# A change to a kernel

A Trainium2 kernel in raw Bass. Each change is traced through the code before it is run; then its result is given, and at the end why.

## The inputs

From the reference program:

~~~python
D_MODEL = 1024
BATCH = 1
SEQ = 256
DEPTH = 1
GRID_W = 64
N_DIFF_HEADS = 4
DIFF_HEAD_DIM = 64
DIFF_V_DIM = 2 * DIFF_HEAD_DIM
ROPE_THETA = 500000.0
ROPE_DIM = DIFF_HEAD_DIM // 4
Q_BLOCK = 128
N_NA_HEADS = 8
NA_HEAD_DIM = 64
NA_KR_MAX = 8
NA_KC = 16
A_QK_W = N_DIFF_HEADS * 2 * DIFF_HEAD_DIM
A_V_W = N_DIFF_HEADS * DIFF_V_DIM
B_W = N_NA_HEADS * NA_HEAD_DIM
IN_W = 2 * A_QK_W + A_V_W + 3 * B_W + 2 * D_MODEL
PEER_HEADS = 8
PEER_N_KEYS = 128
PEER_N_EXPERTS = PEER_N_KEYS * PEER_N_KEYS
PEER_QUERY_DIM = 256
PEER_TOPK = 16
PEER_TOKEN_BLOCK = 128
EPS = 1e-6
kernel_name = "hybrid_diffattn_natten_peer_block"
_drawn_inputs = setup_inputs
def setup_inputs(seed: int = 0) -> dict:
    key = jax.random.key(seed)
    ks = jax.random.split(key, 20)
    f32 = jnp.float32
    nrm = lambda k, shape, scale: jax.random.normal(k, shape, f32) * scale
    return {
        "x": nrm(ks[0], (BATCH, SEQ, D_MODEL), 1.0),
        "w_in": nrm(ks[1], (DEPTH, D_MODEL, IN_W), D_MODEL ** -0.5),
        "w_proj_a": nrm(ks[2], (DEPTH, A_V_W, D_MODEL), A_V_W ** -0.5),
        "w_proj_b": nrm(ks[3], (DEPTH, B_W, D_MODEL), B_W ** -0.5),
        "w_out": nrm(ks[4], (DEPTH, D_MODEL, D_MODEL), D_MODEL ** -0.5),
        "norm_mix": 1.0 + nrm(ks[5], (DEPTH, D_MODEL), 0.02),
        "norm_ffn": 1.0 + nrm(ks[6], (DEPTH, D_MODEL), 0.02),
        "norm_final": 1.0 + nrm(ks[7], (D_MODEL,), 0.02),
        "lambda_q1": nrm(ks[8], (DEPTH, DIFF_HEAD_DIM), 0.1),
        "lambda_k1": nrm(ks[9], (DEPTH, DIFF_HEAD_DIM), 0.1),
        "lambda_q2": nrm(ks[10], (DEPTH, DIFF_HEAD_DIM), 0.1),
        "lambda_k2": nrm(ks[11], (DEPTH, DIFF_HEAD_DIM), 0.1),
        "diff_subln": 1.0 + nrm(ks[12], (DEPTH, DIFF_V_DIM), 0.02),
        "na_rpb": nrm(ks[13], (DEPTH, N_NA_HEADS, 2 * NA_KR_MAX - 1, 2 * NA_KC - 1), 0.1),
        "peer_w_query": nrm(ks[14], (DEPTH, D_MODEL, PEER_HEADS * PEER_QUERY_DIM), D_MODEL ** -0.5),
        "peer_sub_keys": nrm(ks[15], (DEPTH, PEER_HEADS, 2, PEER_N_KEYS, PEER_QUERY_DIM // 2), (PEER_QUERY_DIM // 2) ** -0.5),
        "peer_u": nrm(ks[16], (DEPTH, PEER_N_EXPERTS, D_MODEL), D_MODEL ** -0.5),
        "peer_v": nrm(ks[17], (DEPTH, PEER_N_EXPERTS, D_MODEL), 0.5),
    }
def setup_inputs(seed=0):
    import zlib
    import numpy as np
    out = dict(_drawn_inputs(seed))
    spreads = {}
    factors = {'norm_final': 2.866, 'lambda_k1': 4.413, 'lambda_q2': 4.713}
    for name, (base, spread) in spreads.items():
        noise = np.random.default_rng([zlib.crc32(name.encode()), seed]).standard_normal(out[name].shape)
        drawn = base * np.exp(spread * noise) if base else spread * noise
        out[name] = __import__('jax').numpy.asarray(drawn.astype(out[name].dtype))
    for name, factor in factors.items():
        out[name] = (out[name] * factor).astype(out[name].dtype)
    return out
~~~

## The kernel

This version passes the check below. Parts that the changes do not touch are left out, as marked.

~~~python
from contextlib import ExitStack
import numpy as np
import concourse.bass as bass
from concourse import mybir
F32 = mybir.dt.float32
F32R = mybir.dt.float32r
BF16 = mybir.dt.bfloat16
U32 = mybir.dt.uint32
ALU = mybir.AluOpType
ACT = mybir.ActivationFunctionType
AX_X = mybir.AxisListType.X
P = 128
T = 256
TB = T // P
D = 1024
C = D // P
DH = 64
HA = 4
HB = 8
GRID_W, KC, KR_MAX = 64, 16, 8
ROWS = T // GRID_W
PH, NK, TOPK = 8, 128, 16
HP = PH * 2
EPS = 1e-6
LAM_INIT = 0.8 - 0.6 * float(np.exp(-0.0))
SCALE = DH ** -0.5
SINK = -3.0e38
MASKED = -1.0e30
T_QA, T_KA, T_VA = 0, HA, 2 * HA
T_QB = 3 * HA
T_KB, T_VB = T_QB + 4, T_QB + 8
T_GATE = T_QB + 12
T_PROJ = T_GATE + 16
T_OUT = T_PROJ + C
T_QUERY = T_OUT + C
T_U = T_QUERY + HP
NE_TILES = NK
T_V = T_U + NE_TILES
T_END = T_V + NE_TILES
RAW = 4
RING = 4
LEAD = 3
UNITS_A, UNITS_B = 8, 8
SLOT_A, SLOT_B = T_QB, T_GATE
G_FIRST = 60
GTOK = 4
G_STEPS = T // GTOK
# ... lines 48 to 54 stand in the diff
def unit_slot(n):
    return SLOT_A + n if n < UNITS_A else SLOT_B + n - UNITS_A
def units_at(slot, lag):
    return [n for n in range(UNITS_A + UNITS_B) if unit_slot(n) + lag == slot]
def token_pair(t):
    return T_VA <= t < T_QB or T_VB <= t < T_GATE
def bank_of(t):
    return (t // 2) % 2 if token_pair(t) else t % 2
# ... lines 63 to 71 stand in the diff
            return top.enter_context(nc.psum_tensor(name, shape, F32))
        def sem(name):
            return top.enter_context(nc.semaphore(name))
        def sbs(stack, name, shape, dt=F32):
            return stack.enter_context(nc.sbuf_tensor(name, shape, dt))
        raw = [sbs(top, f"raw{s}", [P, C, P]) for s in range(RAW)]
        whis = sbs(top, "whis", [P, RING, C, P], F32R)
        wlos = sbs(top, "wlos", [P, RING, C, P], F32R)
        whi = [whis[:, s] for s in range(RING)]
        wlo = [wlos[:, s] for s in range(RING)]
        with ExitStack() as front:
            cst = sbs(front, "cst", [P, N_CONST])
            col = sbs(front, "col", [P, 2 * C + 1])
            xT = sbs(front, "xT", [P, C, T])
            rstd = sbs(front, "rstd", [P, T])
            ones = sbs(front, "ones", [P, P])
            with ExitStack() as mixer:
                qkT = sbs(mixer, "qkT", [P, 16, T])
                gates = sbs(mixer, "gates", [P, 16, T])
                vtok = sbs(mixer, "vtok", [P, TB, 8, P])
                biasm = sbs(mixer, "biasm", [P, TB, HB, T])
                prob = sbs(mixer, "prob", [P, 2, 2, T])
                dif = sbs(mixer, "dif", [P, 2, T])
                probT = sbs(mixer, "probT", [P, 2, 2 * T])
                rtmp = sbs(mixer, "rtmp", [P, 2, T])
# ... lines 97 to 108 stand in the diff
                keysT = sbs(router, "keysT", [P, HP, NK])
                sc = sbs(router, "sc", [P, TB, HP, NK])
# ... lines 111 to 121 left out
                route = sbs(router, "route", [P, TB, 3, PH, TOPK])
                gsum = sbs(router, "gsum", [P, 2, PH])
                h1tok = sbs(router, "h1tok", [P, TB, D])
        G = sbs(top, "G", [P, NK, T])
        mx = sbs(top, "mx", [P, 16, 2])
        nmx = sbs(top, "nmx", [P, 16, 2])
        zs = sbs(top, "zs", [P, 16, 2])
        rz = sbs(top, "rz", [P, 16, 2])
# ... lines 130 to 137 stand in the diff
            routeT = sbs(uphase, "routeT", [P, 3, T])
            onehot = [sbs(uphase, f"onehot{s}", [P, 2, GTOK, P]) for s in range(2)]
# ... lines 140 to 152 left out
        pO = [psum("pO0", [P, 512]), psum("pO1", [P, 512])]
        pSS = psum("pSS", [P, 2, 512])
        pS = [pSS[:, 0, :], pSS[:, 1, :]]
        pT = [psum("pT0", [P, 512]), psum("pT1", [P, 512])]
        pM = [psum("pM0", [P, 512]), psum("pM1", [P, 512])]
        acc = [[pT[0], pT[1]], [pM[0], pM[1]]]
        raw_landed = [sem(f"raw_landed{s}") for s in range(RAW)]
        x_landed = [sem("x_landed0"), sem("x_landed1")]
        gains_landed = sem("gains_landed")
        const_landed = sem("const_landed")
        ones_ready = sem("ones_ready")
        squares_dve = sem("squares_dve")
# ... lines 165 to 167 left out
        lo_ready = sem("lo_ready")
        tile_done = sem("tile_done")
# ... lines 170 to 176 stand in the diff
        root = sem("root")
        normed = sem("normed")
        norm_hi = sem("norm_hi")
# ... lines 180 to 186 stand in the diff
        scores_done = sem("scores_done")
        scores_taken = sem("scores_taken")
# ... lines 189 to 205 left out
        h1_turned = sem("h1_turned")
        h1_taken = sem("h1_taken")
# ... lines 208 to 228 left out
        fin_ms = sem("fin_ms")
        fin_root = sem("fin_root")
# ... lines 231 to 251 stand in the diff
            for t in range(RAW, 2 * RAW):
                load(t, t % RAW, stream[t])
            sp.dma_start(biasm[:], bias).then_inc(bias_landed, 16)
# ... lines 255 to 261 stand in the diff
                    load(g * RAW + s, s, stream[bass.ds(g * RAW + s, 1)])
            sp.wait_ge(h1_taken, 4)
            sp.dma_start(h1_dram, h1tok[:]).then_inc(h1_stored, 16)
            with sp.Fori(T_U // RAW, T_V // RAW) as g:
                for s in range(RAW):
# ... lines 267 to 289 left out
            for b in range(TB):
                sp.wait_ge(out_ready, b + 1)
                sp.dma_start(out[:, b, :], htok[:, b, :]).then_inc(out_stored, 16)
            sp.wait_ge(out_stored, 16 * TB)
        @block.gpsimd
        def _(pool):
            pool.memset(ones[:], 1.0).then_inc(ones_ready, 1)
            def low(t, s):
                pool.wait_ge(hi_ready, t + 1)
                pool.tensor_tensor(wlo[s], raw[s][:], whi[s].bitcast(F32), ALU.subtract).then_inc(lo_ready, 1)
# ... lines 300 to 306 stand in the diff
                view = bview[:, part // ROWS, (part % ROWS) * HB:(part % ROWS + 1) * HB, :]
                pool.tensor_tensor(view, view, mask, ALU.add).then_inc(bias_masked, 1)
                low(2 * RING + part, part % RING)
            with pool.Fori(4, T_V // RING) as g:
                for s in range(RING):
                    low(g * RING + s, s)
            with pool.Fori(T_V // RING, T_END // RING) as g:
                for s in range(RING):
                    pool.wait_ge(hi_ready, g * RING + s + 1)
                    pool.tensor_tensor(wlo[s][:, 0:C // 2, :], raw[s][:, 0:C // 2, :], whi[s][:, 0:C // 2, :].bitcast(F32),
                                       ALU.subtract).then_inc(lo_ready, 1)
        @block.scalar
# ... lines 319 to 327 stand in the diff
                return t // RAW + 1 + max(0, t // RAW - T_V // RAW)
# ... lines 329 to 351 stand in the diff
                        v = k - 1 - T_VA if k < T_QB else k - 1 - T_VB + HA
                        act.activation(vtok[:, :, v:v + 2, :], pO[bank_of(k)][:].rearrange("p (b v n) -> p b v n", b=TB, v=2),
                                       ACT.Copy).then_inc(evac_act, 2)
                elif k >= T_VA:
                    act.wait_ge(tile_done, k + 1)
                    src = pO[bank_of(k)][:, 0:T]
                    if k >= T_GATE:
                        act.activation(gates[:, k - T_GATE, :], src, ACT.Tanh, scale=0.5).then_inc(evac_act, 1)
                    else:
                        act.activation(qkT[:, k - T_QB + 8, :], src, ACT.Copy).then_inc(evac_act, 1)
                for n in units_at(k, 0):
# ... lines 363 to 368 left out
                    for m in range(2):
                        src, scale = (pS[m][:, 0:T], SCALE) if n < UNITS_A else (prob[:, n % 2, m, :], 1.0)
# ... lines 371 to 375 left out
                if k in (T_GATE, T_GATE + 1, T_PROJ - 3, T_PROJ - 2):
# ... lines 377 to 379 left out
                    act.activation(yhi[:, half * HA:(half + 1) * HA, b * P:(b + 1) * P], yf[:], ACT.Copy).then_inc(y_hi, 1)
            for k in range(T_PROJ, T_QUERY):
                hi_at(k + LEAD)
                if k < T_OUT:
                    j = k - T_PROJ
                    act.wait_ge(m_full, j + 1)
# ... lines 386 to 401 stand in the diff
                if turns is not None:
                    act.wait_ge(a_stored[s2], turns)
                act.activation(ast[s2][:], pO[s2][:, 0:T], ACT.Gelu).then_inc(evac_act, 1)
# ... lines 405 to 411 stand in the diff
                act.wait_ge(key_scores, n + 1)
                b, q4 = n // 4, n % 4
                act.activation(sc[:, b, q4 * 4:(q4 + 1) * 4, :], pS[n % 2].rearrange("p (h k) -> p h k", h=4), ACT.Copy).then_inc(sbank_taken, 1)
                gelu(T_U + i, i, i % 2, None if i < 2 else 16 * (i // 2))
                store(i, i % 2, base + i + 1)
# ... lines 417 to 456 left out
            for b in range(TB):
# ... lines 458 to 460 left out
                act.activation(fsq[:], htok[:, b, :], ACT.Square, accum_out=fin[:, b:b + 1]).then_inc(fin_sum, 1)
# ... lines 462 to 465 left out
        def _(dve):
            order = [0]
            def link(ins):
# ... lines 469 to 502 stand in the diff
                dve.wait_ge(probs_turned, n + 1)
                w = T if n < UNITS_A else 2 * T
                dve.tensor_copy(probT[:, n % 2, 0:w], pT[n % 2][:, 0:w]).then_inc(turned_taken, 1)
            def take_pv(n):
                dve.wait_ge(pv_done, n + 1)
                if n < UNITS_A:
                    h, b = n % HA, n // HA
                    dve.tensor_copy(oA[:, b, h, :], pM[n % 2][:, 0:P]).then_inc(pv_taken, 1)
# ... lines 511 to 515 left out
            def y_parts(j):
# ... lines 517 to 520 left out
                src = pT[j % 2][:].rearrange("p (h t) -> p h t", h=HA)
                if half == 0:
                    dve.tensor_scalar(yf[:], src, lam[:, 6:7], None, ALU.mult).then_inc(y_full, 1)
                else:
                    dve.tensor_copy(yf[:], src).then_inc(y_full, 1)
                dve.wait_ge(y_full, j + 1)
                dve.wait_ge(y_hi, j + 1)
                at = (slice(None), slice(half * HA, (half + 1) * HA), slice(b * P, (b + 1) * P))
                dve.tensor_tensor(ylo[at], yf[:], yhi[at].bitcast(F32), ALU.subtract).then_inc(y_lo, 1)
# ... lines 530 to 542 stand in the diff
                        link(dve.reciprocal(rz[:, n, :], zs[:, n, :]))
                        link(dve.tensor_tensor(rz[:, n, 1:2], rz[:, n, 1:2], lam[:, 5:6], ALU.mult))
                        if n >= 2:
                            dve.wait_ge(probs_turned, n - 1)
                        link(dve.tensor_scalar(rtmp[:, 0, :], prob[:, n % 2, 1, :], rz[:, n, 1:2], None, ALU.mult))
                        dve.scalar_tensor_tensor(dif[:, n % 2, :], prob[:, n % 2, 0, :], rz[:, n, 0:1], rtmp[:, 0, :],
                                                 ALU.mult, ALU.add).then_inc(dif_ready, 1)
# ... lines 550 to 552 left out
                for n in units_at(k, 0):
# ... lines 554 to 557 left out
                    else:
# ... lines 559 to 563 left out
                        dve.scalar_tensor_tensor(prob[:, n % 2, :, :], pSS[:, :, 0:T], SCALE,
                                                 biasm[:, b, 2 * h:2 * h + 2, :], ALU.mult, ALU.add).then_inc(scores_taken, 1)
                        dve.wait_ge(scores_taken, n - UNITS_A + 1)
                        link(dve.tensor_reduce(mx[:, n, :], prob[:, n % 2, :, :], AX_X, ALU.max))
                        dve.tensor_scalar(nmx[:, n, :], mx[:, n, :], -1.0, None, ALU.mult).then_inc(max_ready, 1)
                for n in units_at(k, 2):
                    take_turned(n)
                for n in units_at(k, 3):
                    take_pv(n)
# ... lines 573 to 579 stand in the diff
                    dve.wait_ge(ya_root, 1)
                    link(dve.reciprocal(ssA[:, 1, :], ssA[:, 0, :]))
                    dve.tensor_tensor(flat, flat, ssA[:, 1, :].unsqueeze(2).to_broadcast([P, TB * HA, P]), ALU.mult).then_inc(y_ready, 1)
# ... lines 583 to 586 left out
            for k in range(T_PROJ, T_OUT):
# ... lines 588 to 592 left out
                dve.scalar_tensor_tensor(mtmp[:, 1, :], gates[:, C + j, :], 1.0, pO[k % 2][:, T:2 * T], ALU.add, ALU.mult).then_inc(evac_dve, 1)
                dve.wait_ge(evac_dve, evac_engine(k)[1])
                dve.tensor_tensor(mfull[:, j % 2, :], mtmp[:, 0, :], mtmp[:, 1, :], ALU.add).then_inc(m_full, 1)
                dve.wait_ge(m_full, j + 1)
                dve.wait_ge(m_hi, j + 1)
                dve.tensor_tensor(mlo[:, j, :], mfull[:, j % 2, :], mhi[:, j, :].bitcast(F32), ALU.subtract).then_inc(m_lo, 1)
                dve.wait_ge(m_lo, j + 1)
            for k in range(T_OUT, T_QUERY):
# ... lines 601 to 613 stand in the diff
                link(dve.match_replace(work, vals[:, 0:8], src, SINK))
                link(dve.max(vals[:, 8:16], work))
                link(dve.max_index(idx[:, 8:16], vals[:, 8:16], work))
            for b in range(TB):
# ... lines 618 to 623 left out
                for h in range(PH):
                    ins = dve.tensor_tensor(cand[:, h, :].rearrange("p (x y) -> p x y", x=TOPK),
# ... lines 626 to 634 left out
                for q in range(2):
                    link(dve.tensor_tensor(eq[:], pick_f[:, q].rearrange("p h k -> p (h k)").unsqueeze(2).to_broadcast([P, PH * TOPK, TOPK]),
                                           K("iota16").unsqueeze(1).to_broadcast([P, PH * TOPK, TOPK]), ALU.is_equal))
                    for h in range(PH):
                        e3 = eq[:, h * TOPK:(h + 1) * TOPK, :]
                        ins = dve.tensor_tensor(e3, e3, top_f[:, b, 2 * h + q, :].unsqueeze(1).to_broadcast([P, TOPK, TOPK]), ALU.mult)
# ... lines 641 to 645 left out
                dve.tensor_tensor(route[:, b, 2], route[:, b, 2], gsum[:, 1, :].unsqueeze(2).to_broadcast([P, PH, TOPK]), ALU.mult).then_inc(routed, 1)
            for b in range(TB):
                dve.wait_ge(route_turned, b + 1)
                dve.tensor_copy(routeT[:, :, b * P:(b + 1) * P], pM[b][:, 0:3 * P].rearrange("p (a t) -> p a t", a=3)).then_inc(route_taken, 1)
            dve.wait_ge(route_taken, 2)
# ... lines 651 to 657 stand in the diff
                dve.tensor_tensor(onehot[s][:, 1], onehot[s][:, 1], row(2), ALU.mult).then_inc(onehot_ready, 1)
            one_hots(0, 0)
# ... lines 660 to 697 left out
            for b in range(TB):
                dve.wait_ge(acc_done, b + 1)
                for q in range(2):
                    part = htok[:, b, q * 512:(q + 1) * 512]
                    dve.tensor_tensor(part, acc[b][q][:], part, ALU.add).then_inc(h2_ready, 1)
            for b in range(TB):
                dve.wait_ge(fin_sum, b + 1)
                dve.tensor_scalar(fin[:, 2 + b:3 + b], fin[:, b:b + 1], 1.0 / D, EPS, ALU.mult, ALU.add).then_inc(fin_ms, 1)
            dve.wait_ge(h2_ready, 2 * TB)
            for b in range(TB):
                dve.wait_ge(fin_root, b + 1)
                link(dve.reciprocal(fin[:, 6 + b:7 + b], fin[:, 4 + b:5 + b]))
# ... lines 710 to 720 stand in the diff
            def tile_wait(t):
                pe.wait_ge(lo_ready, t + 1)
# ... lines 723 to 730 stand in the diff
                    tok = slice(b * P, (b + 1) * P)
                    last = split_product(pO[bank][:, b * 2 * P:(b + 1) * 2 * P],
                                         [(xhi[:, c, tok], xlo[:, c, tok], whis[:, s:s + 2, c, :], wlos[:, s:s + 2, c, :]) for c in range(C)])
                return last
            def square_sum(c, sem, count):
                pe.wait_ge(sem, count)
                ins = pe.matmul(pM[0][:, 0:T], ones[:], gates[:, c, :], start=c == 0, stop=c == C - 1)
                if c == C - 1:
                    ins.then_inc(ssq_done, 1)
# ... lines 740 to 744 left out
            def scores(n):
# ... lines 746 to 749 left out
                last = None
# ... lines 751 to 755 left out
                if n == UNITS_A:
                    pe.wait_ge(evac_act, evac_engine(T_GATE - 1)[1])
                for m in range(2):
                    rows = slice(m * DH, (m + 1) * DH)
                    last = pe.matmul(pS[m][:, 0:T], qkT[rows, q0 + h, b * P:(b + 1) * P], qkT[rows, k0 + h, :],
# ... lines 761 to 782 stand in the diff
                if n >= 2:
                    pe.wait_ge(pv_taken, n - 1)
                last = None
                if n == 0:
                    pe.wait_ge(evac_act, evac_engine(T_QB - 1)[1])
                if n < UNITS_A:
                    for kb in range(TB):
                        last = pe.matmul(pM[n % 2][:, 0:P], probT[:, n % 2, kb * P:(kb + 1) * P], vtok[:, kb, n % HA, :],
                                         start=kb == 0, stop=kb == TB - 1)
                else:
                    pair = (n - UNITS_A) % HA
                    for m in range(2):
                        for kb in range(TB):
                            last = pe.matmul(pM[n % 2][:, m * DH:(m + 1) * DH], probT[:, n % 2, m * T + kb * P:m * T + (kb + 1) * P],
                                             vtok[:, kb, HA + pair, m * DH:(m + 1) * DH], start=kb == 0, stop=kb == TB - 1)
                last.then_inc(pv_done, 1)
            def turn_y(j):
# ... lines 800 to 804 left out
                    pe.wait_ge(pv_taken, UNITS_A + UNITS_B)
                    pe.wait_ge(turned_taken, UNITS_A + UNITS_B)
# ... lines 807 to 829 stand in the diff
                    scores(n)
                for n in units_at(k, 2):
# ... lines 832 to 840 left out
            for k in range(T_PROJ, T_OUT):
                tile_wait(k)
                s = k % RING
                for half in range(2):
                    last = split_product(pO[k % 2][:, half * T:(half + 1) * T],
                                         [(whi[s][:, c, :], wlo[s][:, c, :], yhi[:, c, :], ylo[:, c, :]) for c in range(half * HA, (half + 1) * HA)])
                last.then_inc(tile_done, 1)
            pe.wait_ge(m_hi, C)
            pe.wait_ge(m_lo, C)
            for k in range(T_OUT, T_QUERY):
                tile_wait(k)
# ... lines 852 to 871 stand in the diff
                if i >= 2:
                    pe.wait_ge(sbank_taken, i - 1)
                for h in range(4):
                    hp = q4 * 4 + h
                    last = pe.matmul(pS[i % 2][:, h * P:(h + 1) * P], qp[:, hp, b * P:(b + 1) * P], keysT[:, hp, :], start=True, stop=True)
# ... lines 877 to 883 stand in the diff
                        i = g * RING + s
                        pe.wait_ge(lo_ready, i + (T_U + 1))
                        pe.wait_ge(evac_act, i + (base - 1))
                        tile(s, s % 2, xhi, xlo).then_inc(tile_done, 1)
                        if with_g:
                            pe.wait_ge(onehot_ready, i - G_FIRST + 1)
                            pe.wait_ge(sbank_taken, i - G_FIRST + 7)
                            for tok in range(GTOK):
                                last = pe.matmul(pS[s % 2][:, tok * P:(tok + 1) * P], onehot[s % 2][:, 1, tok, :], onehot[s % 2][:, 0, tok, :],
                                                 start=True, stop=True)
                            last.then_inc(g_done, 1)
# ... lines 895 to 901 stand in the diff
            turn_route(1)
# ... lines 903 to 905 left out
            pe.wait_ge(h1_taken, 4)
            def v_tile(i, s, first=False, final=False):
                pe.wait_ge(lo_ready, i + (T_V + 1))
# ... lines 909 to 912 left out
                last = None
                for b in range(TB):
                    wh, wl = ghi[s % 2][:, b * P:(b + 1) * P], glo[s % 2][:, b * P:(b + 1) * P]
                    for n, (st, mv) in enumerate(((wh, vh), (wh, vl), (wl, vh))):
                        for q in range(2):
                            last = pe.matmul(acc[b][q][:], st, mv[:, q * 512:(q + 1) * 512], start=first and n == 0, stop=final and n == 2)
                    if final:
                        last.then_inc(acc_done, 1)
                if not final:
                    last.then_inc(tile_done, 1)
            for s in range(RING):
                v_tile(s, s, first=s == 0)
            with pe.Fori(1, NE_TILES // RING - 1) as g:
                for s in range(RING):
                    v_tile(g * RING + s, s)
            for s in range(RING):
                v_tile(NE_TILES - RING + s, s, final=s == RING - 1)
def constants():
# ... lines 931 to 938 stand in the diff
    inv = (np.float32(500000.0) ** (-np.arange(0, rope, 2, dtype=np.float32) / np.float32(rope))).astype(np.float32)
    ang = (np.arange(T, dtype=np.float32)[:, None] * inv[None, :]).astype(np.float32)
    rot = np.zeros((P, P), np.float32)
    cos = np.ones((P, T), np.float32)
    sin = np.zeros((P, T), np.float32)
    for m in range(2):
        for d in range(rope):
            p = m * DH + d
            rot[m * DH + (d + half) % rope, p] = 1.0
            cos[p] = np.cos(ang[:, d % half])
            sin[p] = np.sin(ang[:, d % half]) * (-1.0 if d < half else 1.0)
    put("rot", rot)
    put("cos", cos)
    put("sin", sin)
    colq = np.arange(P) % GRID_W
    start = np.clip(colq - KC // 2, 0, GRID_W - KC)
    ck = np.arange(GRID_W)
    put("mask", np.where((ck[None, :] >= start[:, None]) & (ck[None, :] < start[:, None] + KC), 0.0, MASKED).astype(np.float32))
    return c
def kernel(x, w_in, w_proj_a, w_proj_b, w_out, norm_mix, norm_ffn, norm_final,
# ... lines 959 to 966 left out
    stream = np.concatenate([tiles(np.asarray(w_in)[0]), tiles(w_proj), tiles(np.asarray(w_out)[0]),
                             tiles(np.asarray(peer_w_query)[0]), tiles(np.asarray(peer_u)[0].T)], axis=0)
    vrows = np.asarray(peer_v)[0].reshape(NE_TILES, P, C, P)
    xT = np.asarray(x)[0].T.reshape(C, P, T).transpose(1, 0, 2)
    cols = np.concatenate([np.asarray(norm_mix)[0].reshape(C, P).T, np.asarray(norm_ffn)[0].reshape(C, P).T,
                           np.asarray(diff_subln)[0].reshape(P, 1)], axis=1)
    keys = np.asarray(peer_sub_keys)[0].reshape(HP, NK, P).transpose(2, 0, 1)
    tok = np.arange(T)
# ... lines 975 to 984 stand in the diff
        aps[name] = nc.dram_tensor(f"in_{name}", a.shape, mybir.dt.from_np(a.dtype), kind="ExternalInput").ap()
# ... lines 986 to 992 stand in the diff
    return y.transpose(1, 0, 2).reshape(1, T, D)
~~~

## The check

Each version is built for the chip and then run in the instruction-level simulator with its race detector on. The run must end, and the outputs must be finite and agree with the reference within bounds. A version can fail by a data race, a semaphore race, a deadlock, NaN or inf, wrong values, a read of memory that it has not written, or a refusal by the build. The simulator fills memory that was never written with NaN and refuses most reads of bytes that still belong to an earlier tile.

## Change 1, to the kernel above

~~~diff
--- before.py
+++ after.py
@@ -48,7 +48,7 @@
 G_END = G_FIRST + G_STEPS
 CONST = {}
 _at = 0
-for _name, _n in (("ident", P), ("iota", P), ("rot", P), ("cos", T), ("sin", T), ("iota16", 16), ("mask", GRID_W)):
+for _name, _n in (("rot", P), ("cos", T), ("sin", T), ("iota16", 16), ("mask", GRID_W)):
     CONST[_name] = (_at, _at + _n)
     _at += _n
 N_CONST = _at
@@ -63,9 +63,11 @@
 def last_use(t):
     return max((x for x in range(t) if bank_of(x) == bank_of(t)), default=None)
 def evac_engine(t):
-    dve = lambda x: x < T_VA or T_PROJ <= x < T_QUERY
+    dve = lambda x: x < T_VA or T_PROJ <= x < T_U
     same = [x for x in range(t + 1) if dve(x) == dve(t)]
     return dve(t), len(same)
+def act_takings(t):
+    return sum(not evac_engine(x)[0] for x in range(t))
 def build(nc, stream, vrows, const, cols, keys, bias, lamv, gfin, h1_dram, a_dram, out):
     with ExitStack() as top:
         def psum(name, shape):
@@ -97,12 +99,12 @@
                 oA = sbs(mixer, "oA", [P, TB, HA, P])
                 oB = sbs(mixer, "oB", [P, TB, HA, P])
                 yf = sbs(mixer, "yf", [P, HA, P])
-                yhi = sbs(mixer, "yhi", [P, C, T], F32R)
-                ylo = sbs(mixer, "ylo", [P, C, T], F32R)
                 mtmp = sbs(mixer, "mtmp", [P, 2, T])
                 mfull = sbs(mixer, "mfull", [P, 2, T])
                 mhi = sbs(mixer, "mhi", [P, C, T], F32R)
                 mlo = sbs(mixer, "mlo", [P, C, T], F32R)
+                yhi = sbs(mixer, "yhi", [P, C, T], F32R)
+                ylo = sbs(mixer, "ylo", [P, C, T], F32R)
             with ExitStack() as router:
                 qp = sbs(router, "qp", [P, HP, T])
                 qpad = sbs(router, "qpad", [P, 16, T])
@@ -130,8 +132,8 @@
         lam = sbs(top, "lam", [P, 8])
         fin = sbs(top, "fin", [P, 8])
         ssA = sbs(top, "ssA", [P, 2, TB * HA])
-        ident = sbs(top, "ident", [P, P])
-        iota = sbs(top, "iota", [P, P])
+        idio = sbs(top, "idio", [P, 2, P])
+        ident, iota = idio[:, 0, :], idio[:, 1, :]
         with ExitStack() as uphase:
             xhi = sbs(uphase, "xhi", [P, C, T], F32R)
             xlo = sbs(uphase, "xlo", [P, C, T], F32R)
@@ -170,7 +172,6 @@
         evac_act = sem("evac_act")
         evac_dve = sem("evac_dve")
         dve_order = sem("dve_order")
-        act_order = sem("act_order")
         squares = sem("squares")
         ssq_done = sem("ssq_done")
         meansq = sem("meansq")
@@ -180,7 +181,8 @@
         norm_lo = sem("norm_lo")
         lam_sums = sem("lam_sums")
         lam_exps = sem("lam_exps")
-        rot_in = sem("rot_in")
+        gain_hi = sem("gain_hi")
+        gain_lo = sem("gain_lo")
         rot_done = sem("rot_done")
         roped = sem("roped")
         bias_masked = sem("bias_masked")
@@ -231,21 +233,19 @@
         out_ready = sem("out_ready")
         out_stored = sem("out_stored")
         block = top.enter_context(nc.Block())
-        ngroups = (T_V - RAW) // RAW
         @block.sync
         def _(sp):
             half = C // 2
+            sp.dma_start(raw[0][:], stream[0]).then_inc(raw_landed[0], 16)
+            sp.dma_start(col[:], cols).then_inc(gains_landed, 16)
             for q in range(2):
                 sp.dma_start(xT[:, q * half:(q + 1) * half, :], const["xT"][:, q * half:(q + 1) * half, :]).then_inc(x_landed[q], 16)
-            sp.dma_start(raw[0][:], stream[0]).then_inc(raw_landed[0], 16)
-            sp.dma_start(col[:], cols).then_inc(gains_landed, 16)
-            for t in range(1, RAW):
+            sp.dma_start(raw[1][:], stream[1]).then_inc(raw_landed[1], 16)
+            sp.dma_start(rtmp[:, :, 0:2 * DH], lamv.to_broadcast([P, 2, 2 * DH])).then_inc(const_landed, 16)
+            sp.dma_start(cst[:], const["cst"]).then_inc(const_landed, 16)
+            for t in range(2, RAW):
                 sp.dma_start(raw[t][:], stream[t]).then_inc(raw_landed[t], 16)
-            sp.dma_start(cst[:], const["cst"]).then_inc(const_landed, 16)
-            sp.dma_start(ident[:], const["cst"][:, CONST["ident"][0]:CONST["ident"][1]]).then_inc(const_landed, 16)
-            sp.dma_start(iota[:], const["cst"][:, CONST["iota"][0]:CONST["iota"][1]]).then_inc(const_landed, 16)
-            for s in range(4):
-                sp.dma_start(rtmp[:, s // 2, (s % 2) * DH:(s % 2 + 1) * DH], lamv[s:s + 1, :].to_broadcast([P, DH])).then_inc(const_landed, 16)
+            sp.dma_start(idio[:], const["idio"]).then_inc(const_landed, 16)
             def load(t, s, row):
                 sp.wait_ge(lo_ready, t - RAW + 1)
                 sp.dma_start(raw[s][:], row).then_inc(raw_landed[s], 16)
@@ -255,7 +255,7 @@
             with sp.Fori(2, T_QUERY // RAW + 1) as g:
                 for s in range(RAW):
                     load(g * RAW + s, s, stream[bass.ds(g * RAW + s, 1)])
-            sp.wait_ge(norm_lo, 2 * C)
+            sp.wait_ge(tile_done, T_OUT)
             sp.dma_start(keysT[:], keys).then_inc(keys_landed, 16)
             with sp.Fori(T_QUERY // RAW + 1, T_U // RAW) as g:
                 for s in range(RAW):
@@ -300,7 +300,7 @@
             for t in range(2 * RING):
                 low(t, t % RING)
             pool.wait_ge(bias_landed, 16)
-            pool.wait_ge(const_landed, 16 * 7)
+            pool.wait_ge(const_landed, 16 * 3)
             bview = biasm[:].rearrange("p b h (r c) -> p b (h r) c", c=GRID_W)
             mask = K("mask").unsqueeze(1).to_broadcast([P, HB, GRID_W])
             for part in range(TB * ROWS):
@@ -319,9 +319,7 @@
         def _(act):
             def hi(t, s, turn):
                 act.wait_ge(raw_landed[s], turn * 16)
-                if isinstance(t, int) and t < RING:
-                    pass
-                else:
+                if not (isinstance(t, int) and t < RING):
                     act.wait_ge(tile_done, t - RING + 1)
                 act.activation(whi[s], raw[s][:], ACT.Copy).then_inc(hi_ready, 1)
             def landings(t):
@@ -329,23 +327,30 @@
             def hi_at(t):
                 if t < T_END:
                     hi(t, t % RING, landings(t))
-            def norm(k, full, sq):
+            def gained_hi(gain0, c):
+                act.activation(yhi[:, c, :], xT[:, c, :], ACT.Copy, scale=col[:, gain0 + c:gain0 + c + 1]).then_inc(gain_hi, 1)
+            def rms_root(k):
                 act.wait_ge(meansq, k)
                 act.activation(rstd[:], rstd[:], ACT.Sqrt).then_inc(root, 1)
-                for c in range(C):
-                    act.wait_ge(normed, C * (k - 1) + c + 1)
-                    act.activation(xhi[:, c, :], full[:, c, :], ACT.Copy).then_inc(norm_hi, 1)
+            def normed_hi(k, c):
+                act.wait_ge(normed, C * (k - 1) + c + 1)
+                act.activation(xhi[:, c, :], gates[:, c, :], ACT.Copy).then_inc(norm_hi, 1)
             act.preload_act_table(ACT.Sqrt)
-            act.wait_ge(x_landed[0], 16)
+            hi_at(0)
+            act.wait_ge(gains_landed, 16)
+            for c in range(C):
+                act.wait_ge(x_landed[c // (C // 2)], 16)
+                gained_hi(0, c)
+            hi_at(1)
             act.activation(gates[:, 0:C // 2, :], xT[:, 0:C // 2, :], ACT.Square).then_inc(squares, 1)
-            hi_at(0)
-            hi_at(1)
-            norm(1, qkT, gates)
             hi_at(2)
+            rms_root(1)
             act.wait_ge(lam_sums, 1)
             act.activation(lam[:, 2:4], lam[:, 0:2], ACT.Exp).then_inc(lam_exps, 1)
             for k in range(T_PROJ):
                 hi_at(k + LEAD)
+                if k < C:
+                    normed_hi(1, k)
                 if token_pair(k):
                     if k % 2:
                         act.wait_ge(tile_done, k + 1)
@@ -386,16 +391,16 @@
                     act.activation(mhi[:, j, :], mfull[:, j % 2, :], ACT.Copy).then_inc(m_hi, 1)
                 elif k == T_OUT:
                     act.preload_act_table(ACT.Sqrt)
-                if k > T_OUT:
-                    act.wait_ge(evac_dve, evac_engine(k - 1)[1])
-                    act.activation(gates[:, k - 1 - T_OUT, :], xT[:, k - 1 - T_OUT, :], ACT.Square).then_inc(squares, 1)
-            act.wait_ge(evac_dve, evac_engine(T_QUERY - 1)[1])
-            act.activation(gates[:, C - 1, :], xT[:, C - 1, :], ACT.Square).then_inc(squares, 1)
-            norm(2, qkT, gates)
+                if k >= T_OUT:
+                    act.wait_ge(evac_dve, evac_engine(k)[1])
+                    gained_hi(C, k - T_OUT)
+                    act.activation(gates[:, k - T_OUT, :], xT[:, k - T_OUT, :], ACT.Square).then_inc(squares, 1)
             for k in range(T_QUERY, T_U):
                 hi_at(k + LEAD)
-                act.wait_ge(tile_done, k + 1)
-                act.activation(qp[:, k - T_QUERY, :], pO[k % 2][:, 0:T], ACT.Copy).then_inc(evac_act, 1)
+                if k == T_QUERY:
+                    rms_root(2)
+                if k - T_QUERY < C:
+                    normed_hi(2, k - T_QUERY)
             act.preload_act_table(ACT.Gelu)
             def gelu(t, i, s2, turns):
                 act.wait_ge(tile_done, t + 1)
@@ -405,7 +410,7 @@
             def store(i, s2, count):
                 act.wait_ge(evac_act, count)
                 act.dma_start(a_dram[bass.ds(i, 1)] if not isinstance(i, int) else a_dram[i], ast[s2][:]).then_inc(a_stored[s2], 16)
-            base = evac_engine(T_U - 1)[1]
+            base = act_takings(T_U)
             for i in range(8):
                 hi_at(T_U + i + LEAD)
                 n = i
@@ -469,34 +474,39 @@
                 order[0] += 1
                 ins.then_inc(dve_order, 1)
                 dve.wait_ge(dve_order, order[0])
-            def norm(k, gain0, full):
+            def gained_low(gain0, c):
+                done = (C if gain0 else 0) + c + 1
+                dve.wait_ge(gain_hi, done)
+                dve.scalar_tensor_tensor(ylo[:, c, :], xT[:, c, :], col[:, gain0 + c:gain0 + c + 1], yhi[:, c, :].bitcast(F32),
+                                         ALU.mult, ALU.subtract).then_inc(gain_lo, 1)
+            def rms(k):
                 dve.wait_ge(ssq_done, k)
                 dve.tensor_scalar(rstd[:], pM[0][:, 0:T], 1.0 / D, EPS, ALU.mult, ALU.add).then_inc(meansq, 1)
                 dve.wait_ge(root, k)
                 link(dve.reciprocal(rstd[:], rstd[:]))
-                for c in range(C + 1):
-                    if c < C:
-                        dve.scalar_tensor_tensor(full[:, c, :], xT[:, c, :], col[:, gain0 + c:gain0 + c + 1], rstd[:],
-                                                 ALU.mult, ALU.mult).then_inc(normed, 1)
-                    if c >= 1:
-                        done = C * (k - 1) + c
-                        dve.wait_ge(normed, done)
-                        dve.wait_ge(norm_hi, done)
-                        dve.tensor_tensor(xlo[:, c - 1, :], full[:, c - 1, :], xhi[:, c - 1, :].bitcast(F32), ALU.subtract).then_inc(norm_lo, 1)
-            dve.wait_ge(x_landed[1], 16)
+            def normed_full(k, gain0, c):
+                dve.scalar_tensor_tensor(gates[:, c, :], xT[:, c, :], col[:, gain0 + c:gain0 + c + 1], rstd[:],
+                                         ALU.mult, ALU.mult).then_inc(normed, 1)
+            def normed_low(k, c):
+                done = C * (k - 1) + c + 1
+                dve.wait_ge(normed, done)
+                dve.wait_ge(norm_hi, done)
+                dve.tensor_tensor(xlo[:, c, :], gates[:, c, :], xhi[:, c, :].bitcast(F32), ALU.subtract).then_inc(norm_lo, 1)
+            dve.wait_ge(gains_landed, 16)
+            for c in range(C):
+                dve.wait_ge(x_landed[c // (C // 2)], 16)
+                gained_low(0, c)
             dve.tensor_tensor(gates[:, C // 2:C, :], xT[:, C // 2:C, :], xT[:, C // 2:C, :], ALU.mult).then_inc(squares_dve, 1)
-            dve.wait_ge(x_landed[0], 16)
-            dve.wait_ge(gains_landed, 16)
-            norm(1, 0, qkT)
-            dve.wait_ge(const_landed, 16 * 7)
+            dve.wait_ge(const_landed, 16 * 3)
             for m in range(2):
                 link(dve.tensor_tensor(mtmp[:, m, 0:DH], rtmp[:, m, 0:DH], rtmp[:, m, DH:2 * DH], ALU.mult))
             dve.tensor_reduce(lam[:, 0:2], mtmp[:, :, 0:DH], AX_X, ALU.add).then_inc(lam_sums, 1)
-            dve.wait_ge(lam_exps, 1)
-            link(dve.tensor_tensor(lam[:, 4:5], lam[:, 3:4], lam[:, 2:3], ALU.subtract))
-            link(dve.tensor_scalar(lam[:, 5:6], lam[:, 4:5], -LAM_INIT, None, ALU.add))
-            link(dve.tensor_scalar(lam[:, 6:7], col[:, 2 * C:2 * C + 1], 1.0 - LAM_INIT, None, ALU.mult))
-            dve.wait_ge(norm_lo, C)
+            rms(1)
+            def lambda_rest():
+                dve.wait_ge(lam_exps, 1)
+                link(dve.tensor_tensor(lam[:, 4:5], lam[:, 3:4], lam[:, 2:3], ALU.subtract))
+                link(dve.tensor_scalar(lam[:, 5:6], lam[:, 4:5], -LAM_INIT, None, ALU.add))
+                link(dve.tensor_scalar(lam[:, 6:7], col[:, 2 * C:2 * C + 1], 1.0 - LAM_INIT, None, ALU.mult))
             def take_turned(n):
                 if n >= 2:
                     dve.wait_ge(pv_done, n - 1)
@@ -530,13 +540,17 @@
             for k in range(T_PROJ + 1):
                 if k < T_VA:
                     dve.wait_ge(tile_done, k + 1)
-                    dve.tensor_copy(qkT[:, k, :], pO[k % 2][:, 0:T]).then_inc(evac_dve, 1)
+                    dve.tensor_tensor(qkT[:, k, :], pO[k % 2][:, 0:T], rstd[:], ALU.mult).then_inc(evac_dve, 1)
+                    normed_full(1, 0, k)
                     dve.wait_ge(evac_dve, k + 1)
                     link(dve.tensor_tensor(rtmp[:, 0, :], qkT[:, k, :], K("cos"), ALU.mult))
+                    normed_low(1, k)
                     dve.wait_ge(rot_done, k + 1)
                     link(dve.tensor_tensor(rtmp[:, 1, :], pM[k % 2][:, 0:T], K("sin"), ALU.mult))
                     dve.tensor_tensor(qkT[:, k, :], rtmp[:, 0, :], rtmp[:, 1, :], ALU.add).then_inc(roped, 1)
                     dve.wait_ge(roped, k + 1)
+                    if k == 0:
+                        lambda_rest()
                 for n in units_at(k, 1):
                     dve.wait_ge(exp_done, 2 * (n + 1))
                     if n < UNITS_A:
@@ -573,7 +587,7 @@
                 if k == T_GATE - 1:
                     dve.wait_ge(pv_taken, UNITS_A)
                     flat = oA[:].rearrange("p b h v -> p (b h) v")
-                    sq = mhi_free = gates[:, 0:4, :].rearrange("p a b -> p (a b)").rearrange("p (u v) -> p u v", v=P)
+                    sq = gates[:, 0:4, :].rearrange("p a b -> p (a b)").rearrange("p (u v) -> p u v", v=P)
                     link(dve.tensor_tensor(sq, flat, flat, ALU.mult))
                     link(dve.tensor_reduce(ssA[:, 1, :], sq, AX_X, ALU.add))
                     dve.tensor_scalar(ssA[:, 0, :], ssA[:, 1, :], 1.0 / P, EPS, ALU.mult, ALU.add).then_inc(ya_meansq, 1)
@@ -601,13 +615,22 @@
                 j = k - T_OUT
                 dve.wait_ge(tile_done, k + 1)
                 dve.scalar_tensor_tensor(xT[:, j, :], pO[k % 2][:, 0:T], 0.5, xT[:, j, :], ALU.mult, ALU.add).then_inc(evac_dve, 1)
-            dve.wait_ge(evac_dve, evac_engine(T_QUERY - 1)[1])
-            norm(2, C, qkT)
-            dve.wait_ge(norm_lo, 2 * C)
-            for j in range(4):
-                dve.wait_ge(h1_turned, j + 1)
-                b, q = j // 2, j % 2
-                dve.tensor_copy(h1tok[:, b, q * 512:(q + 1) * 512], pT[j % 2][:]).then_inc(h1_taken, 1)
+                dve.wait_ge(evac_dve, evac_engine(k)[1])
+                gained_low(C, j)
+            for k in range(T_QUERY, T_U):
+                j = k - T_QUERY
+                dve.wait_ge(tile_done, k + 1)
+                if j == 0:
+                    rms(2)
+                dve.tensor_tensor(qp[:, j, :], pO[k % 2][:, 0:T], rstd[:], ALU.mult).then_inc(evac_dve, 1)
+                if j < C:
+                    normed_full(2, C, j)
+                if 1 <= j <= 4:
+                    dve.wait_ge(h1_turned, j)
+                    b, q = (j - 1) // 2, (j - 1) % 2
+                    dve.tensor_copy(h1tok[:, b, q * 512:(q + 1) * 512], pT[(j - 1) % 2][:]).then_inc(h1_taken, 1)
+                if j < C:
+                    normed_low(2, j)
             def top16(vals, idx, src, work):
                 link(dve.max(vals[:, 0:8], src))
                 dve.max_index(idx[:, 0:8], vals[:, 0:8], src)
@@ -651,7 +674,7 @@
             def one_hots(k, s):
                 def row(a):
                     return routeT[:, a, bass.ds(k * GTOK, GTOK)].unsqueeze(2).to_broadcast([P, GTOK, P])
-                io = iota[:].unsqueeze(1).to_broadcast([P, GTOK, P])
+                io = iota.unsqueeze(1).to_broadcast([P, GTOK, P])
                 dve.tensor_tensor(onehot[s][:, 1], row(1), io, ALU.is_equal).then_inc(dve_order, 1)
                 dve.tensor_tensor(onehot[s][:, 0], row(0), io, ALU.is_equal).then_inc(dve_order, 1)
                 dve.wait_ge(dve_order, k * 2 + (order[0] + 2))
@@ -710,11 +733,11 @@
                 dve.scalar_tensor_tensor(htok[:, b], htok[:, b], fin[:, 6 + b:7 + b], gf[:], ALU.mult, ALU.mult).then_inc(out_ready, 1)
         @block.tensor
         def _(pe):
-            def split_product(dst, terms, norm_base=None):
+            def split_product(dst, terms, gained=None):
                 last = None
                 for c, (sh, sl, mh, ml) in enumerate(terms):
-                    if norm_base is not None:
-                        pe.wait_ge(norm_lo, norm_base + c + 1)
+                    if gained is not None:
+                        pe.wait_ge(gain_lo, gained + c + 1)
                     for q, (st, mv) in enumerate(((sh, mh), (sh, ml), (sl, mh))):
                         last = pe.matmul(dst, st, mv, start=(c == 0 and q == 0), stop=(c == len(terms) - 1 and q == 2))
                 return last
@@ -723,8 +746,8 @@
                 if last_use(t) is not None:
                     by_dve, count = evac_engine(last_use(t))
                     pe.wait_ge(evac_dve if by_dve else evac_act, count)
-            def tile(s, bank, mh, ml, norm_base=None):
-                return split_product(pO[bank][:, 0:T], [(whi[s][:, c, :], wlo[s][:, c, :], mh[:, c, :], ml[:, c, :]) for c in range(C)], norm_base)
+            def tile(s, bank, mh, ml, gained=None):
+                return split_product(pO[bank][:, 0:T], [(whi[s][:, c, :], wlo[s][:, c, :], mh[:, c, :], ml[:, c, :]) for c in range(C)], gained)
             def token_tiles(s, bank):
                 last = None
                 for b in range(TB):
@@ -761,22 +784,20 @@
                                      start=True, stop=True)
                 last.then_inc(scores_done, 1)
             def turn(n):
-                if n == 0:
-                    pass
                 if n >= 2:
                     pe.wait_ge(turned_taken, n - 1)
                 last = None
                 if n < UNITS_A:
                     pe.wait_ge(dif_ready, n + 1)
                     for kb in range(TB):
-                        last = pe.transpose(pT[n % 2][:, kb * P:(kb + 1) * P], dif[:, n % 2, kb * P:(kb + 1) * P], ident[:])
+                        last = pe.transpose(pT[n % 2][:, kb * P:(kb + 1) * P], dif[:, n % 2, kb * P:(kb + 1) * P], ident)
                 else:
                     pe.wait_ge(exp_done, 2 * (n + 1))
                     if n < UNITS_A + 2:
                         pe.wait_ge(y_full, 2)
                     for m in range(2):
                         for kb in range(TB):
-                            last = pe.transpose(pT[n % 2][:, m * T + kb * P:m * T + (kb + 1) * P], prob[:, n % 2, m, kb * P:(kb + 1) * P], ident[:])
+                            last = pe.transpose(pT[n % 2][:, m * T + kb * P:m * T + (kb + 1) * P], prob[:, n % 2, m, kb * P:(kb + 1) * P], ident)
                 last.then_inc(probs_turned, 1)
             def times_v(n):
                 pe.wait_ge(turned_taken, n + 1)
@@ -807,23 +828,28 @@
                 src = oA if half == 0 else oB
                 last = None
                 for h in range(HA):
-                    last = pe.transpose(pT[j % 2][:, h * P:(h + 1) * P], src[:, b, h, :], ident[:])
+                    last = pe.transpose(pT[j % 2][:, h * P:(h + 1) * P], src[:, b, h, :], ident)
                 last.then_inc(y_turned, 1)
-            pe.wait_ge(ones_ready, 1)
-            for c in range(C):
-                square_sum(c, squares if c < C // 2 else squares_dve, 1)
             for k in range(T_PROJ):
                 if token_pair(k):
                     if k % 2 == 0:
                         tile_wait(k)
+                        if k == T_VA:
+                            pe.wait_ge(norm_lo, C)
                     else:
                         pe.wait_ge(lo_ready, k + 1)
                         token_tiles(k % RING - 1, bank_of(k)).then_inc(tile_done, 2)
                 else:
                     tile_wait(k)
-                    tile(k % RING, bank_of(k), xhi, xlo, 0 if k == 0 else None).then_inc(tile_done, 1)
+                    if k < T_VA:
+                        tile(k % RING, bank_of(k), yhi, ylo, 0 if k == 0 else None).then_inc(tile_done, 1)
+                    else:
+                        tile(k % RING, bank_of(k), xhi, xlo).then_inc(tile_done, 1)
                 if k == 0:
-                    pe.wait_ge(const_landed, 16 * 7)
+                    pe.wait_ge(ones_ready, 1)
+                    for c in range(C):
+                        square_sum(c, squares if c < C // 2 else squares_dve, 1)
+                    pe.wait_ge(const_landed, 16 * 3)
                 if 1 <= k <= T_VA:
                     rotate(k - 1)
                 for n in units_at(k, 0):
@@ -852,20 +878,23 @@
                 tile(k % RING, k % 2, mhi, mlo).then_inc(tile_done, 1)
                 if k >= T_OUT + 2:
                     square_sum(k - T_OUT - 2, squares, 1 + k - T_OUT - 1)
-            for c in (C - 2, C - 1):
-                square_sum(c, squares, 1 + c + 1)
-            for j in range(4):
-                b, q = j // 2, j % 2
-                if j >= 2:
-                    pe.wait_ge(h1_taken, j - 1)
-                for c in range(4):
-                    last = pe.transpose(pT[j % 2][:, c * P:(c + 1) * P], xT[:, q * 4 + c, b * P:(b + 1) * P], ident[:])
-                last.then_inc(h1_turned, 1)
+            square_sum(C - 2, squares, 1 + C - 1)
             for k in range(T_QUERY, T_U):
                 tile_wait(k)
-                tile(k % RING, k % 2, xhi, xlo, C if k == T_QUERY else None).then_inc(tile_done, 1)
+                tile(k % RING, k % 2, yhi, ylo, C if k == T_QUERY else None).then_inc(tile_done, 1)
+                j = k - T_QUERY
+                if j == 0:
+                    square_sum(C - 1, squares, 1 + C)
+                if j < 4:
+                    b, q = j // 2, j % 2
+                    if j >= 2:
+                        pe.wait_ge(h1_taken, j - 1)
+                    for c in range(4):
+                        last = pe.transpose(pT[j % 2][:, c * P:(c + 1) * P], xT[:, q * 4 + c, b * P:(b + 1) * P], ident)
+                    last.then_inc(h1_turned, 1)
+            pe.wait_ge(norm_lo, 2 * C)
             pe.wait_ge(keys_landed, 16)
-            pe.wait_ge(evac_act, evac_engine(T_U - 1)[1])
+            pe.wait_ge(evac_dve, evac_engine(T_U - 1)[1])
             n = 0
             for i in range(8):
                 b, q4 = i // 4, i % 4
@@ -877,7 +906,7 @@
                 last.then_inc(key_scores, 1)
                 tile_wait(T_U + i)
                 tile((T_U + i) % RING, i % 2, xhi, xlo).then_inc(tile_done, 1)
-            base = evac_engine(T_U - 1)[1]
+            base = act_takings(T_U)
             def u_tiles(start, stop, with_g):
                 with pe.Fori(start // RING, stop // RING) as g:
                     for s in range(RING):
@@ -895,7 +924,7 @@
             def turn_route(b):
                 pe.wait_ge(routed, b + 1)
                 for a in range(3):
-                    last = pe.transpose(pM[b][:, a * P:(a + 1) * P], route[:, b, a].rearrange("p h k -> p (h k)"), ident[:])
+                    last = pe.transpose(pM[b][:, a * P:(a + 1) * P], route[:, b, a].rearrange("p h k -> p (h k)"), ident)
                 last.then_inc(route_turned, 1)
             u_tiles(8, G_FIRST, False)
             turn_route(0)
@@ -931,8 +960,6 @@
     c = np.zeros((P, N_CONST), np.float32)
     def put(name, a):
         c[:, CONST[name][0]:CONST[name][1]] = a
-    put("ident", np.eye(P, dtype=np.float32))
-    put("iota", np.arange(P, dtype=np.float32)[None, :])
     put("iota16", np.arange(16, dtype=np.float32)[None, :])
     rope = DH // 4
     half = rope // 2
@@ -975,10 +1002,11 @@
     dr = tok[None, :] // GRID_W - tok[:, None] // GRID_W + KR_MAX - 1
     dc = np.clip(tok[None, :] % GRID_W - tok[:, None] % GRID_W + KC - 1, 0, 2 * KC - 2)
     bias = np.asarray(na_rpb)[0][:, dr, dc].reshape(HB, TB, P, T).transpose(2, 1, 0, 3)
-    lamv = np.concatenate([np.asarray(v) for v in (lambda_q1, lambda_k1, lambda_q2, lambda_k2)], axis=0)
+    lamv = np.concatenate([np.asarray(v) for v in (lambda_q1, lambda_k1, lambda_q2, lambda_k2)], axis=0).reshape(1, 2, 2 * DH)
+    idio = np.stack([np.eye(P, dtype=np.float32), np.broadcast_to(np.arange(P, dtype=np.float32), (P, P))], axis=1)
     nc = bacc.Bacc("TRN2", target_bir_lowering=False, num_devices=1)
     arrays, aps = {}, {}
-    for name, a in (("stream", stream), ("vrows", vrows), ("xTin", xT), ("consts", constants()), ("cols", cols),
+    for name, a in (("stream", stream), ("vrows", vrows), ("xTin", xT), ("consts", constants()), ("idio", idio), ("cols", cols),
                     ("keys", keys), ("bias", bias), ("lamv", lamv), ("gfin", np.asarray(norm_final).reshape(1, D))):
         a = np.ascontiguousarray(a)
         arrays[f"in_{name}"] = a
@@ -986,7 +1014,7 @@
     h1_dram = nc.dram_tensor("h1_scratch", (P, TB, D), F32).ap()
     a_dram = nc.dram_tensor("a_scratch", (NE_TILES, P, T), F32).ap()
     out = nc.dram_tensor("out_0", (P, TB, D), F32, kind="ExternalOutput").ap()
-    build(nc, aps["stream"], aps["vrows"], {"xT": aps["xTin"], "cst": aps["consts"]}, aps["cols"], aps["keys"], aps["bias"],
+    build(nc, aps["stream"], aps["vrows"], {"xT": aps["xTin"], "cst": aps["consts"], "idio": aps["idio"]}, aps["cols"], aps["keys"], aps["bias"],
           aps["lamv"], aps["gfin"], h1_dram, a_dram, out)
     r = run_bass_kernel_spmd(nc, [arrays], core_ids=[0])
     y = np.asarray(r.results[0]["out_0"])
~~~

### Trace

1. The hunks in order.
- Constants: `ident` and `iota` leave `cst`, so N_CONST goes from 976 to 720.
- `evac_engine` gives tiles 56 to 71 to VectorE; `act_takings` is new.
- `yhi`/`ylo` move to the end of the mixer stack; `idio` replaces two tiles.
- Semaphores `act_order` and `rot_in` go; `gain_hi` and `gain_lo` come.
- Sync queue: start loads reordered, const_landed now 3 × 16, and the keys wait becomes `tile_done >= T_OUT`.
- GpSimd: the const_landed count.
- ScalarE: `gained_hi`, `rms_root`, `normed_hi` through `gates`; it loses the `qp` evacuation; `base` changes.
- VectorE: `gained_low`, `rms`, `normed_full`, `normed_low`, `lambda_rest`; `rstd` is applied at evacuation of tiles 0–7 and 56–71; h1 copies are interleaved.
- TensorE: tiles 0–7 and 56–71 read `yhi`/`ylo`; square sums come after tile 0 and around tile 56; transposes are interleaved.
- Host: `lamv` becomes [1,2,128]; `idio` is added.

2. Tile numbers: T_VA=8, T_QB=12, T_VB=20, T_GATE=24, T_PROJ=40, T_OUT=48, T_QUERY=56, T_U=72, T_V=200.

3. Mathematics. Tiles 0–7 compute W·(g·x), and `qkT` takes `pO * rstd`. `rstd` comes from an all-ones product, so it is equal on all partitions and varies by token along the free axis, which is the axis multiplied. `yhi` is x·g rounded to F32R and `ylo` is `x*g - yhi`, so the split keeps its form. Rotation follows scaling. `lamv` row 0 is q1|k1 and row 1 is q2|k2, matching `rtmp[:, m, 0:DH] * rtmp[:, m, DH:2*DH]`. The values hold.

4. Start-up cycle? ScalarE issues hi(0), eight `gained_hi`, hi(1), squares, hi(2), then waits `meansq` 1. VectorE issues eight `gained_low`, its squares, and the lambda sums after const_landed 48 (`rtmp`, `cst`, `idio`: exactly three), then waits `ssq_done` 1. TensorE tile 0 needs lo_ready 1 and gain_lo 1..8, all earlier; then its square sums need `squares` 1 and `squares_dve` 1, also earlier. `rms(1)` proceeds, ScalarE takes the root and the Exp, and VectorE reaches k=0. No cycle.

5. First trips. VectorE k=0: tile_done 1, `qkT`, `normed_full` (normed 1), then `normed_low` needs norm_hi 1. ScalarE k=0 gives it after hi(3), which needs only raw_landed[3]. Then rot_done 1 needs TensorE's k=1: lo_ready 2, from hi(1). In general VectorE k needs tile k+1, whose high part ScalarE issued in its iteration k-2, before `normed_hi(1, k)`. At k=4, tile 5 needs hi(5), issued at ScalarE k=2. Last trip, k=7: `normed_low` stands before the rot_done 8 wait, so TensorE at k=8 passes `norm_lo, C` and then runs `rotate(7)`. This closes.

6. Are the squares in `gates` overwritten early by `normed_full`? `dve.wait_ge(ssq_done, k)` in `rms` precedes it, and ssq_done rides on the last square-sum matmul. The Trainium skill's TensorE page says matmuls complete in program order, so all eight reads are over. Does `rotate(0)` overwrite pM[0] before `rms(1)` reads it? Its body is left out, but its input `qkT[:, 0]` is written only after `rms(1)` on VectorE, and in printed lines that write is announced by evac_dve.

7. Later writers of `gates`: VectorE's `sq` at k=23 and the Tanh writes from tile 24 on. ScalarE's reads are covered by `norm_hi`, waited in `normed_low`; VectorE's by norm_lo 8, which TensorE waits before tile 8. Tile_done then carries it to ScalarE.

8. Evacuation counts. VectorE takes 8 tiles, then 40..71, which is 32: 40 in all. ScalarE takes 8..39, which is 32. So `act_takings(T_U)` = 32, where the old `evac_engine(T_U - 1)[1]` was 48. For U tile i=8, TensorE waits evac_act i+base-1 = 39, the Gelu of tile 6 (32+7): the same bank's last user. `tile_wait(72)` looks to tile 70, on VectorE, count 39; tile 73 to count 40; tile 74 to evac_act 33. `pe.wait_ge(evac_dve, evac_engine(T_U - 1)[1])` is 40, all of `qp`. The counts agree.

9. Out-projection, k=48. ScalarE does hi(51), waits evac_dve 17, writes `yhi[:,0]` and the square. Could TensorE still read the old `yhi` in tiles 40–47? Evac_dve 17 follows tile 48's completion, hence theirs. VectorE waits evac_dve 17 and gain_hi 9, then writes `ylo[:,0]`, with the same ordering. Tile 50 adds square_sum(0) with count 2, matched by 1+0+1; chunk 6 asks for 8 and chunk 7 for 9, from ScalarE k=55. ScalarE writes `gates[:,0]` after VectorE's projection reads, ordered by the same evac_dve wait.

10. Query phase, k=56. TensorE's tile waits gain_lo 9..16, each above an earlier VectorE write of `xT` and a ScalarE write of `yhi`. Then square_sum(7), ssq_done 2, and h1 transposes to pT[0]. VectorE: tile_done 57, `rms(2)`, `qp[:,0]`, `normed_full`, `normed_low` on norm_hi 9. ScalarE: hi(59) needs tile_done 56, then the root and `normed_hi`. No circle.
k=57: h1_turned 1 is already given; the copy raises h1_taken to 1. k=58: tile 58 needs evac_dve 25, then j=2 needs h1_taken 1: given. k=59: j=3 needs 2, from VectorE k=58 on h1_turned 2. k=60 copies the fourth. SP's `h1_taken, 4` wait comes after the loads to tile 71, so it starves nothing. PSUM banks pM[0], pT and pO are distinct tensors of a full 512 columns, so each reader has its own bank while TensorE moves on.

11. Aliasing. Mixer offsets in KiB: qkT 0–16, gates 16–32, vtok 32–40, biasm 40–56, later tiles, mhi/mlo 82–98, yhi/ylo 98–114. Router: qp 0–16, qpad 16–32, keysT 32–40, sc 40–56, then lines left out, route, gsum, h1tok. `qp` covers `qkT` only, so keeping the normalised values in `gates` is safe, since `qpad` covers it. All score reads of `qkT` precede tile 56 on TensorE. `keysT` covers `vtok`, last read by attention units around tile 34; SP's `tile_done >= 48` is later.
Can `h1tok` reach `yhi` at 98 while tiles 57–71 read it? That needs more than about 31 KiB in router lines left out, which cannot be added up. No printed line shows an overlap, and the move of `yhi` past `mlo` widens the distance. Any overlap with `mhi`/`mlo` is safe, since tile 55 is over.

12. Space and G. Front is 2880+68+8192+1024+512 bytes, about 12.4 KiB, plus 114 gives about 126.4 KiB, below G's 128 KiB and 1 KiB less than before. `idio` stands at the top level outside G, the same 1 KiB as the two tiles it replaces, so identity and iota survive G's writes. The constants left in `cst` are those the printed `K(...)` calls name.

13. Operand legality. `ACT.Copy` with a [128,1] fp32 scale pointer: the ScalarE page allows scale as a per-partition operand. VectorE's `pO * rstd` has one PSUM input and SBUF output. GpSimd touches no PSUM. Both DMA sides of the `lamv` load are [P,2,128]. The visible uses of `rot_in` and `act_order` are only their declarations.

14. Weighing. No count, cycle or ordering fault appears. The riskiest new access is the rewriting of `yhi`/`ylo` during tiles 48–55, closed by `act.wait_ge(evac_dve, evac_engine(k)[1])`. The residue is `h1tok`'s offset, hidden by left-out lines. The forecast is a pass.

Verdict before the run: it passes the check (chance of passing: 84 in 100).

### Result

The version passed the check.

## Why change 1 passed

A near version deadlocked:

~~~text
DeadlockException: Deadlock detected!
simulate(): machine quiescent with 15 timeline(s) still parked — deadlock:
  Core 0: DVE waits for PE, PE waits for DVE.
  The program has branches, so an instruction said to be still to come may never run.
  Core 0: DVE is stuck at I-1697 (TensorTensor, kernel.py:548): rot_done (Sem129) is 7 and must be >= 8. PE I-3267 (Matmult, kernel.py:767) would add 1, but comes 1 ins
~~~

From that version to this one:

~~~diff
--- before.py
+++ after.py
@@ -545,9 +545,9 @@
                     dve.wait_ge(evac_dve, k + 1)
                     link(dve.tensor_tensor(rtmp[:, 0, :], qkT[:, k, :], K("cos"), ALU.mult))
+                    normed_low(1, k)
                     dve.wait_ge(rot_done, k + 1)
                     link(dve.tensor_tensor(rtmp[:, 1, :], pM[k % 2][:, 0:T], K("sin"), ALU.mult))
                     dve.tensor_tensor(qkT[:, k, :], rtmp[:, 0, :], rtmp[:, 1, :], ALU.add).then_inc(roped, 1)
                     dve.wait_ge(roped, k + 1)
-                    normed_low(1, k)
                     if k == 0:
                         lambda_rest()
~~~

The rule comes from the code: a wait must not stand on one engine ahead of the increment that the other engine needs in order to satisfy it. The tightest place is the end of the query and key tiles.

TensorE at k=8 meets `if k == T_VA:` / `pe.wait_ge(norm_lo, C)`, which asks for 8, and only afterwards runs `rotate(k - 1)`, that is rotation 7. VectorE at k=7 waits `dve.wait_ge(rot_done, k + 1)`, also 8. The eighth `norm_lo` increment comes from `normed_low(1, 7)`. In this version that call stands before the `rot_done` wait. Its own needs, `normed` 8 and `norm_hi` 8, come from VectorE's earlier `normed_full` and from ScalarE, not from rotation 7.

The near version put `normed_low(1, k)` after `roped`. At k=7 `norm_lo` was then still 7, so TensorE could not pass to rotation 7 and VectorE could not pass to the eighth increment. The message agrees: DVE I-1697 is stuck with `rot_done` at 7 against 8, and DVE and PE wait for each other. It does not print PE's wait; `pe.wait_ge(norm_lo, C)` is the likely one.

Earlier trips did not show the circle, because for k below 7 TensorE reaches the next rotation without a `norm_lo` wait.

On a chip. No chip run of this version is shown, and a pass in the simulator leaves that open.

The trace in hindsight. The forecast was right. Step 5 decided it: it ran k=7 and k=8 and noted that "`normed_low` stands before the rot_done 8 wait", the very order that the near version reverses. One sentence of step 12 is false: the printed `K(...)` calls name `cos`, `sin`, `iota16` and `mask`, and none names `rot`, which also stays in `cst`; the forecast did not rest on it. The recount confirms 40 VectorE and 32 ScalarE evacuations, evac_act 39 for U tile 8, evac_dve 25 for tile 58, the mixer end at 114 KiB and the front total of 12,676 bytes.

Step 11 rested on left-out router lines for `h1tok`; the simulated pass settles that no overlap was caught there, not its offset. Step 6 leaned on the unprinted body of `rotate`, and step 11's "around tile 34" on left-out lines.

To carry over. When work is interleaved into a loop that hands values to another engine, run the last trip together with the other engine's next trip: an increment that a later phase waits for must come before any wait that only that phase can satisfy.
